# A change to a kernel

A Trainium2 kernel in Tile. Each change is traced through the code before it is run; then its result is given, and at the end why.

## The inputs

From the reference program:

~~~python
D_MODEL = 1024
BATCH = 1
SEQ = 512
DEPTH = 1
D_FF = 2816
MLSTM_HEADS = 4
MLSTM_DQK = 128
MLSTM_DV = 256
MLSTM_CHUNK = 64
CONV_WIDTH = 4
FOX_HEADS = 16
FOX_DH = 64
FOX_BLOCK = 128
N_MOD = 9
EPS = 1e-6
MLSTM_QK = MLSTM_HEADS * MLSTM_DQK
MLSTM_V = MLSTM_HEADS * MLSTM_DV
FOX_W = FOX_HEADS * FOX_DH
MIX_SPLITS = (MLSTM_QK, MLSTM_QK, MLSTM_V, MLSTM_V, MLSTM_HEADS, MLSTM_HEADS, FOX_W, FOX_W, FOX_W, FOX_HEADS, D_MODEL, D_MODEL)
MIX_WIDTH = 2 * MLSTM_QK + 2 * MLSTM_V + 2 * MLSTM_HEADS + 3 * FOX_W + FOX_HEADS + 2 * D_MODEL
kernel_name = "hybrid_mlstm_fox_macaron_adaln"
_drawn_inputs = setup_inputs
def setup_inputs(seed: int = 0) -> dict:
    key = jax.random.key(seed)
    ks = jax.random.split(key, 24)
    f32 = jnp.float32
    L = DEPTH
    D = D_MODEL
    def nrm(k, shape, scale):
        return jax.random.normal(k, shape, f32) * scale
    def gain(k, shape):
        return 1.0 + 0.05 * jax.random.normal(k, shape, f32)
    offs = _mix_offsets()
    b_mix = nrm(ks[9], (L, MIX_WIDTH), 0.02)
    b_mix = b_mix.at[:, offs[5]:offs[6]].add(jnp.linspace(3.0, 6.0, MLSTM_HEADS))
    b_mix = b_mix.at[:, offs[9]:offs[10]].add(jnp.linspace(2.0, 7.0, FOX_HEADS))
    return {
        "x": nrm(ks[0], (BATCH, SEQ, D), 1.0),
        "c": nrm(ks[1], (BATCH, D), 1.0),
        "w_ada": nrm(ks[2], (L, D, N_MOD * D), 0.5 * D ** -0.5),
        "b_ada": nrm(ks[3], (L, N_MOD * D), 0.02),
        "ffn1_norm_g": gain(ks[4], (L, D)),
        "ffn1_w_in": nrm(ks[5], (L, D, 2 * D_FF), D ** -0.5),
        "ffn1_w_out": nrm(ks[6], (L, D_FF, D), D_FF ** -0.5),
        "mix_norm_g": gain(ks[7], (L, D)),
        "w_mix": nrm(ks[8], (L, D, MIX_WIDTH), D ** -0.5),
        "b_mix": b_mix,
        "conv_w": nrm(ks[10], (L, CONV_WIDTH, 2 * MLSTM_QK), CONV_WIDTH ** -0.5),
        "conv_b": nrm(ks[11], (L, 2 * MLSTM_QK), 0.02),
        "mlstm_norm_g": gain(ks[12], (L, MLSTM_HEADS, MLSTM_DV)),
        "fox_q_norm_g": gain(ks[13], (L, FOX_HEADS, FOX_DH)),
        "fox_k_norm_g": gain(ks[14], (L, FOX_HEADS, FOX_DH)),
        "w_branch_a": nrm(ks[15], (L, MLSTM_V, D), MLSTM_V ** -0.5),
        "w_branch_b": nrm(ks[16], (L, FOX_W, D), FOX_W ** -0.5),
        "w_out": nrm(ks[17], (L, D, D), D ** -0.5),
        "ffn2_norm_g": gain(ks[18], (L, D)),
        "ffn2_w_in": nrm(ks[19], (L, D, 2 * D_FF), D ** -0.5),
        "ffn2_w_out": nrm(ks[20], (L, D_FF, D), D_FF ** -0.5),
    }
def setup_inputs(seed=0):
    import zlib
    import numpy as np
    out = dict(_drawn_inputs(seed))
    spreads = {}
    factors = {'b_ada': 3.69,
     'ffn1_norm_g': 7.629,
     'mix_norm_g': 8.0,
     'conv_b': 64.0,
     'mlstm_norm_g': 44.7,
     'fox_q_norm_g': 8.0,
     'fox_k_norm_g': 8.0,
     'ffn2_norm_g': 7.689,
     'conv_w': 3.448}
    for name, (base, spread) in spreads.items():
        noise = np.random.default_rng([zlib.crc32(name.encode()), seed]).standard_normal(out[name].shape)
        drawn = base * np.exp(spread * noise) if base else spread * noise
        out[name] = __import__('jax').numpy.asarray(drawn.astype(out[name].dtype))
    for name, factor in factors.items():
        out[name] = (out[name] * factor).astype(out[name].dtype)
    return out
~~~

## The kernel

This version passes the check below. Parts that the changes do not touch are left out, as marked.

~~~python
from contextlib import ExitStack
import concourse.bass as bass
from concourse import mybir
from concourse.masks import make_identity
F32 = mybir.dt.float32
F32R = mybir.dt.float32r
I32 = mybir.dt.int32
AF = mybir.ActivationFunctionType
ALU = mybir.AluOpType
AX = mybir.AxisListType
PSUM = bass.MemoryType.PSUM
DRAM = bass.MemoryType.DRAM
P = 128
T = 512
NT = 4
D = 1024
NK = 8
FF = 2816
NJ = 22
EPS = 1e-6
# ... lines 21 to 28 stand in the diff
MUL, ADD, SUB, MAX, MIN = ALU.mult, ALU.add, ALU.subtract, ALU.max, ALU.min
class Layer:
    def __init__(self, tc, es, A, out, dbg=None):
        self.tc, self.nc, self.es, self.A, self.out = tc, tc.nc, es, A, out
        self.dbg = dbg or {}
        pool = lambda name, **k: es.enter_context(tc.tile_pool(name=name, **k))
        self.cp = pool("const", bufs=1)
# ... lines 36 to 38 left out
        self.sp = pool("small", bufs=4)
        self.pg = pool("pg", bufs=4, space=PSUM)
        self.pt = pool("pt", bufs=4, space=PSUM)
        self.dp = pool("scr", bufs=1, space=DRAM)
        self.n = 0
    def nm(self, s):
        self.n += 1
        return f"{s}_{self.n}"
# ... lines 47 to 49 left out
    def raw(self, shape, dmas):
        t = self.wp.tile(shape, F32, name=self.nm("raw"), tag="raw", bufs=3)
# ... lines 52 to 54 left out
    def split(self, src, shape):
        nc = self.nc
        hi = self.wp.tile(shape, F32R, name=self.nm("wh"), tag="wh", bufs=4)
        lo = self.wp.tile(shape, F32R, name=self.nm("wl"), tag="wl", bufs=4)
        nc.scalar.activation(hi, src, AF.Copy)
        nc.vector.tensor_tensor(lo, src, hi, op=SUB)
        return hi, lo
    def w_stat(self, w, c0):
        sh = [P, NK, P]
        r = self.raw(sh, [(lambda t: t, w[:, c0:c0 + P].rearrange("(k p) n -> p k n", p=P))])
        return self.split(r, sh)
    def w_mov(self, w, r0, c0):
        sh = [P, 2, 512]
        r = self.raw(sh, [(lambda t: t, w[r0:r0 + 2 * P, c0:c0 + 512].rearrange("(k p) n -> p k n", p=P))])
        return self.split(r, sh)
    def mm3(self, ps, lh, ll, rh, rl, start, stop):
        mm = self.nc.tensor.matmul
        mm(ps, lh, rh, start=start, stop=False)
        mm(ps, lh, rl, start=False, stop=False)
        mm(ps, ll, rh, start=False, stop=stop)
    def gbank(self, shape=(P, 512)):
        return self.pg.tile(list(shape), F32, name=self.nm("g"), tag="g")
    def tbank(self, shape=(P, 512)):
        return self.pt.tile(list(shape), F32, name=self.nm("t"), tag="t")
    def rsqrt(self, v, n):
        nc, sp = self.nc, self.sp
        y = sp.tile([P, n], F32, name=self.nm("rq"), tag=f"rq{n}", bufs=4)
        t = sp.tile([P, n], F32, name=self.nm("rt"), tag=f"rt{n}", bufs=2)
        V = nc.vector
        V.tensor_scalar(y.bitcast(I32), v.bitcast(I32), 1, None, op0=ALU.logical_shift_right)
        V.tensor_scalar(y.bitcast(I32), y.bitcast(I32), -1, 0x5F3759DF, op0=MUL, op1=ADD)
        for _ in range(3):
            if n == 1:
                V.tensor_scalar(t, y, y, v, op0=MUL, op1=MUL)
            else:
                V.tensor_tensor(t, y, y, op=MUL)
                V.tensor_tensor(t, t, v, op=MUL)
            V.tensor_scalar(t, t, -0.5, 1.5, op0=MUL, op1=ADD)
            V.tensor_tensor(y, t, y, op=MUL)
# ... lines 94 to 107 stand in the diff
        put(R_CB, row(A["conv_b"]))
        put(R_QK, row(bm[:, 0:1024]))
        put(R_GG, row(bm[:, GA:GA + 2048]))
        put(R_MG, A["mlstm_norm_g"][0].rearrange("h (r p) -> (h r) p", p=P))
        put(R_FQ, A["fox_q_norm_g"][0].rearrange("(r h) p -> r (h p)", h=2))
        put(R_FK, A["fox_k_norm_g"][0].rearrange("(r h) p -> r (h p)", h=2))
        put(R_OM, row(bm[:, OM:OM + 1024]))
# ... lines 115 to 121 stand in the diff
        nc.gpsimd.memset(self.one, 1.0)
        self.oneR = cp.tile([P, 1], F32R, name="oneR")
        nc.scalar.activation(self.oneR, self.one, AF.Copy)
        self.mod_d = self.dp.tile([9, D], F32, name="mod_d")
# ... lines 126 to 139 stand in the diff
    def x_load(self, src):
        for tb in range(NT):
            for h in range(2):
                self.nc.sync.dma_start(self.x[tb][h], src[tb * P:(tb + 1) * P, h * 512:(h + 1) * 512])
    def u_tiles(self):
        self.uh = [self.up.tile([P, T], F32R, name=self.nm("uh"), tag=f"uh{k}") for k in range(NK)]
        self.ul = [self.up.tile([P, T], F32R, name=self.nm("ul"), tag=f"ul{k}") for k in range(NK)]
    def xnorm(self, tb, pool, in_place=False):
        nc, sp = self.nc, self.sp
        xn = pool.tile([P, 2, 512], F32, name=self.nm("xn"), tag="xn", bufs=2)
        ss = sp.tile([P, 2], F32, name=self.nm("ss"), tag="ss")
        v = sp.tile([P, 1], F32, name=self.nm("v"), tag="v")
        for h in range(2):
            nc.scalar.activation(xn[:, h, :], self.x[tb][h], AF.Square, accum_out=ss[:, h:h + 1])
        nc.vector.tensor_tensor(v, ss[:, 0:1], ss[:, 1:2], op=ADD)
        nc.vector.tensor_scalar(v, v, 1.0 / D, EPS, op0=MUL, op1=ADD)
        r = self.rsqrt(v, 1)
# ... lines 157 to 168 stand in the diff
        self.u_tiles()
        for hf in range(2):
            xn = [self.xnorm(2 * hf + i, pool) for i in range(2)]
            for k2 in range(NK // 2):
                b = self.tbank()
                for kk in range(2):
                    for i in range(2):
                        k = 2 * k2 + kk
                        nc.tensor.transpose(b[:, kk * 256 + i * P:kk * 256 + (i + 1) * P],
                                            xn[i][k // 4][:, k % 4 * P:(k % 4 + 1) * P], self.ident)
                for kk in range(2):
# ... lines 180 to 188 stand in the diff
        nc, A = self.nc, self.A
        acc = pool.tile([P, D], F32, name=self.nm("acc"), tag="xn", bufs=2)
        br = pool.tile([1, D], F32, name=self.nm("br"), tag="xn", bufs=2)
        for k in range(NK):
            r = self.raw([P, D], [(lambda t: t, A["w_ada"][0, k * P:(k + 1) * P, v * D:(v + 1) * D])])
            if k == 0:
                nc.sync.dma_start(br, A["b_ada"][:, v * D:(v + 1) * D])
                nc.vector.tensor_scalar(acc, r, self.ccol[:, 0:1], None, op0=MUL)
            else:
                nc.vector.scalar_tensor_tensor(acc, r, self.ccol[:, k:k + 1], acc, op0=MUL, op1=ADD)
            if k == NK - 1:
                hi, lo = self.split(acc, [P, D])
                for h in range(2):
                    b = bank()
                    s = slice(h * 512, (h + 1) * 512)
                    nc.tensor.matmul(b[0:1, :], self.oneR, hi[:, s], start=True, stop=False)
                    nc.tensor.matmul(b[0:1, :], self.oneR, lo[:, s], start=False, stop=True)
                    nc.vector.tensor_tensor(br[:, s], b[0:1, :], br[:, s], op=ADD)
                nc.sync.dma_start(self.mod_d[v:v + 1, :], br)
            yield
    def mod_cols(self, v, gain):
        nc, sp, cp = self.nc, self.sp, self.cp
        r = sp.tile([16, P], F32, name=self.nm("mr"), tag="mr", bufs=1)
        nc.sync.dma_start(r, self.mod_d[v:v + 2, :].rearrange("v (k p) -> (v k) p", p=P))
        b = self.tbank()
        nc.tensor.transpose(b[:, 0:16], r, self.ident[:16, :16])
        sh = cp.tile([P, NK], F32, name=f"sh{v}")
        G = cp.tile([P, NK], F32, name=f"G{v}")
        nc.vector.tensor_copy(sh, b[:, 0:NK])
        nc.vector.scalar_tensor_tensor(G, b[:, NK:2 * NK], 1.0, gain, op0=ADD, op1=MUL)
# ... lines 219 to 234 left out
    def ffn_in(self, w_in, j0, hp, tp, extra=None):
# ... lines 236 to 242 left out
    def ffn_in_halves(self, w_in, nj, hp, tp):
# ... lines 244 to 246 left out
        for h in range(2):
            for j in range(nj):
                c0, c1 = h * 256, (h + 1) * 256
# ... lines 250 to 252 left out
    def token_gemm(self, lhs, nk, w, half, done, tail=2, extra=None):
        nch = nk // 2
        bank = self.tbank if half == 0 else self.gbank
        ps = [bank() for _ in range(NT)]
        def step(tb, ch, wc):
            for k2 in range(2):
                k = 2 * ch + k2
                lh, ll = lhs(k)
                self.mm3(ps[tb], lh[:, tb * P:(tb + 1) * P], ll[:, tb * P:(tb + 1) * P],
                         wc[0][:, k2, :], wc[1][:, k2, :], k == 0, k == nk - 1)
# ... lines 263 to 269 left out
        for tb in range(NT):
# ... lines 271 to 273 left out
    def residual(self, factor, v, half, tp, final=False, ffn=True):
        nc = self.nc
        g = self.mod_bcast(v, half, tp)
        def done(tb, half, ps):
            s = slice(half * 512, (half + 1) * 512)
            t = tp.tile([P, 512], F32, name=self.nm("rs"), tag="t2", bufs=5 if ffn else 3)
            nc.vector.scalar_tensor_tensor(t, ps, factor, g, op0=MUL, op1=MUL)
            x = self.x[tb][half]
            nc.vector.tensor_tensor(x, x, t, op=ADD)
            if final:
                nc.sync.dma_start(self.out[0, tb * P:(tb + 1) * P, s], x)
        return done
    def start(self, hp, tp):
        nc, A, sp, cp = self.nc, self.A, self.sp, self.cp
# ... lines 288 to 291 left out
        xn = [self.xnorm(tb, tp, True) for tb in range(NT)]
        self.u_tiles()
        NJ0 = 3
        acc_ps = [self.gbank() for _ in range(4)] + [self.tbank() for _ in range(2)]
        cb = self.tbank()
        for k in range(NK):
            col = {}
            a = tp.tile([P, 2, P], F32, name=self.nm("ac"), tag="ac", bufs=2)
            for q in range(2):
# ... lines 301 to 304 left out
                for i in range(4):
                    cc = self.ccol[:, 4 * q + i:4 * q + i + 1]
                    if q + i == 0:
                        nc.vector.tensor_scalar(a, r[:, i], cc, None, op0=MUL)
                    else:
                        nc.vector.scalar_tensor_tensor(a, r[:, i], cc, a, op0=MUL, op1=ADD)
            for v in range(2):
# ... lines 312 to 320 stand in the diff
                                w_in[k * P:(k + 1) * P, i * FF:i * FF + NJ0 * P]) for i in range(2)])
            wh, wl = self.split(wr, sh)
# ... lines 323 to 329 stand in the diff
                    self.mm3(acc_ps[2 * j + i], wh[:, i, s], wl[:, i, s], self.uh[k], self.ul[k], k == 0, k == NK - 1)
        self.x_tiles()
# ... lines 332 to 337 stand in the diff
        w = A["w_mix"][0]
        sh = [P, NK, 96]
        r = self.wp.tile(sh, F32, name="rawg", tag="raw", bufs=3)
        nc.gpsimd.memset(r, 0.0)
        for c, o, n in ((0, IG, 4), (32, FG, 4), (64, FFG, 16)):
            nc.sync.dma_start(r[:, :, c:c + n], w[:, o:o + n].rearrange("(k p) n -> p k n", p=P))
        ps = self.gbank()
        self.gemm_stat(ps, self.split(r, sh), 0, T)
        t = lambda n, p=96: mp.tile([p, T], F32, name=n, tag=n, bufs=1)
        zf, e, l, F = t("gz"), t("ge"), t("gl"), t("gF")
        nc.vector.tensor_scalar(zf, ps[:96, :], self.gbias, None, op0=ADD)
        nc.scalar.activation(e, zf, AF.Abs)
        nc.scalar.activation(e, e, AF.Exp, scale=-1.0)
        nc.scalar.activation(l, e, AF.Ln, bias=1.0)
        nc.vector.scalar_tensor_tensor(l, zf, 0.0, l, op0=MIN, op1=SUB)
        nc.gpsimd.memset(e, 0.0)
        nc.vector.tensor_tensor_scan(F, l, e, 0.0, op0=ADD, op1=ADD)
        fs, M, gm = t("gfs", 4), t("gM", 4), t("ggm", 64)
        nc.gpsimd.memset(gm, 0.0)
        nc.scalar.activation(fs, F[32:36, :], AF.Copy)
        nc.vector.tensor_tensor(gm[0:4, :], zf[0:4, :], fs, op=SUB)
        nc.vector.tensor_tensor_scan(M, gm[0:4, :], gm[0:4, :], 0.0, op0=MAX, op1=MAX)
        nc.vector.tensor_tensor(fs, fs, M, op=ADD)
        nc.scalar.activation(gm[32:36, :], fs, AF.Exp, scale=-1.0)
        b = self.tbank()
        for tb in range(NT):
            nc.tensor.transpose(b[:, tb * 64:(tb + 1) * 64], gm[:, tb * P:(tb + 1) * P], self.ident[:64, :64])
        self.gcol = yp.tile([P, NT, 64], F32, name="gcol")
        nc.vector.tensor_copy(self.gcol, b[:, 0:256].rearrange("p (b c) -> p b c", b=NT))
        af = t("gaf", 80)
        nc.scalar.activation(af[64:80, :], F[64:80, :], AF.Copy, scale=-8.0)
# ... lines 369 to 372 left out
    def qk_conv(self, m, ps, ap, tp):
        nc, ca = self.nc, self.colA
        z = tp.tile([P, T + 4], F32, name=self.nm("cz"), tag="cz", bufs=2)
        y = tp.tile([P, T], F32, name=self.nm("cy"), tag="cy", bufs=2)
        nc.gpsimd.memset(z[:, 0:3], 0.0)
        nc.scalar.activation(z[:, 3:3 + T], ps, AF.Identity, bias=ca[:, R_QK + m:R_QK + m + 1])
        cw = lambda j: ca[:, R_CW + 8 * j + m:R_CW + 8 * j + m + 1]
        nc.vector.tensor_scalar(y, z[:, 0:T], cw(0), ca[:, R_CB + m:R_CB + m + 1], op0=MUL, op1=ADD)
        for j in range(1, 4):
            nc.vector.scalar_tensor_tensor(y, z[:, j:j + T], cw(j), y, op0=MUL, op1=ADD)
        nc.scalar.activation(y, y, AF.Silu)
        hi = ap.tile([P, T], F32R, name=self.nm("qkh"), tag="qk", bufs=16)
        lo = ap.tile([P, T], F32R, name=self.nm("qkl"), tag="qk", bufs=16)
        nc.scalar.activation(hi, y, AF.Copy)
        nc.vector.tensor_tensor(lo, y, hi, op=SUB)
        self.qk[m] = (hi, lo)
    def bias_bcast(self, pieces, ip):
        t = ip.tile([P, 512], F32, name=self.nm("bb"), tag="bb", bufs=1)
        c = 0
        for o, n in pieces:
            self.nc.sync.dma_start(t[:, c:c + n], self.A["b_mix"][0:1, o:o + n].to_broadcast([P, n]))
            c += n
# ... lines 395 to 415 stand in the diff
        vt = []
        for i in range(2):
            pair = [ap.tile([P, NT, 258], F32R, name=self.nm("vm"), tag="vm", bufs=6) for _ in range(2)]
            nc.scalar.activation(pair[0][:, :, 256:258], self.onz, AF.Copy)
            nc.scalar.activation(pair[1][:, :, 256:258], self.onz, AF.Copy, scale=0.0)
            vt.append(pair)
        def done(tb, ps):
            f = ip.tile([P, 512], F32, name=self.nm("vf"), tag="t2", bufs=3)
            nc.vector.tensor_tensor(f, ps, bb, op=ADD)
            for i in range(2):
                hi, lo = vt[i]
                s = slice(i * 256, (i + 1) * 256)
                nc.scalar.activation(hi[:, tb, 0:256], f[:, s], AF.Copy)
                nc.vector.tensor_tensor(lo[:, tb, 0:256], f[:, s], hi[:, tb, 0:256], op=SUB)
        def mk(ch):
            def make():
# ... lines 432 to 443 stand in the diff
        b4 = lambda t: t.rearrange("p (b t) -> p b t", b=NT)
        nc.gpsimd.tensor_tensor(b4(Mm), b4(Mb), self.maskM[:, None, :].to_broadcast([P, NT, P]), op=ADD)
        W = ip.tile([P, 1280], F32, name=self.nm("W"), tag="p6", bufs=5)
        Wh = ip.tile([P, 1280], F32R, name=self.nm("Wh"), tag="p6", bufs=5)
        Wl = ip.tile([P, 1280], F32R, name=self.nm("Wl"), tag="p6", bufs=5)
        for sb in range(NT):
            c0 = sb * P
            w = T - c0
            wd = max(w, 256)
            ps = self.tbank()
            s = slice(c0, c0 + P)
            self.mm3(ps[:, T - wd:], kh[:, s], kl[:, s], qh[:, T - wd:], ql[:, T - wd:], True, True)
            g = self.gcol[:, sb, h:h + 1]
            o = W_OFF[sb]
            nc.scalar.activation(W[:, o:o + P], Mm[:, s], AF.Exp, scale=-1.0, bias=g)
            if w > P:
                nc.scalar.activation(W[:, o + P:o + w], Mb[:, c0 + P:], AF.Exp, scale=-1.0, bias=g)
            ws = slice(o, o + w)
# ... lines 462 to 467 stand in the diff
            if tb % 2 == 0:
                h2 = ip.tile([P, 2, 256], F32, name=self.nm("hn"), tag="tok", bufs=4)
            ps = self.tbank()
            for sb in range(tb + 1):
                o = W_OFF[sb] + (tb - sb) * P
                self.mm3(ps[:, :258], Wh[:, o:o + P], Wl[:, o:o + P], vh[:, sb, :], vl[:, sb, :], sb == 0, sb == tb)
            d = sp.tile([P, 1], F32, name=self.nm("d"), tag="d", bufs=4)
            nc.vector.tensor_scalar(d, ps[:, 256:257], -1.0, self.gcol[:, tb, 32 + h:33 + h], op0=MUL, op1=MAX)
            nc.vector.tensor_tensor(d, d, ps[:, 256:257], op=MAX)
            nc.vector.reciprocal(d, d)
            hn = h2[:, tb % 2, :]
            nc.vector.tensor_scalar(hn, ps[:, 0:256], d, None, op0=MUL)
            j = ip.tile([P, 256], F32, name=self.nm("hj"), tag="t2", bufs=3)
            nc.scalar.activation(j, hn, AF.Square, accum_out=ss[:, tb:tb + 1])
            hs.append(hn)
        v = sp.tile([P, NT], F32, name=self.nm("hv"), tag="hv", bufs=2)
# ... lines 484 to 492 stand in the diff
        tok = [ip.tile([P, 512], F32, name=self.nm("tk"), tag="tok", bufs=4) for _ in range(NT)]
        ss = sp.tile([P, NT, 8], F32, name=self.nm("fs"), tag="fs", bufs=2)
        def done(tb, ps):
            nc.vector.tensor_tensor(tok[tb], ps, bb, op=ADD)
            j = ip.tile([P, 512], F32, name=self.nm("fj"), tag="t2", bufs=3)
            nc.scalar.activation(j, tok[tb], AF.Square)
            nc.vector.tensor_reduce(ss[:, tb, :], j.rearrange("p (h d) -> p h d", h=8), AX.X, ADD)
        def mk(ch):
            def make():
                sh = [P, 2, 512]
                rows = w[ch * 256:(ch + 1) * 256]
                r = self.raw(sh, [(lambda t, i=i: t[:, :, i * 256:(i + 1) * 256],
                                   rows[:, c + o:c + o + 256].rearrange("(k p) n -> p k n", p=P))
                                  for i, c in enumerate((QF, KF))])
# ... lines 507 to 534 stand in the diff
            f = ip.tile([P, 256], F32, name=self.nm("vg"), tag="t2", bufs=3)
            nc.vector.tensor_tensor(f, ps[:, :256], bv[:, :256], op=ADD)
            for pr in range(2):
                f2 = f[:, pr * P:(pr + 1) * P].rearrange("p (h d) -> p h d", h=2)
                nc.scalar.activation(vt[pr][:, tb, :, 0:64], f2, AF.Copy)
                nc.gpsimd.tensor_tensor(vt[pr][:, tb, :, 64:P], f2, vt[pr][:, tb, :, 0:64], op=SUB)
        def mkv(ch):
            def make():
                sh = [P, 4, 256]
                r = self.raw(sh, [(lambda t: t, w[ch * 512:(ch + 1) * 512, VF + o:VF + o + 256]
                                   .rearrange("(k p) n -> p k n", p=P))])
# ... lines 546 to 558 stand in the diff
        Am = ip.tile([P, T], F32, name=self.nm("Am"), tag="bc", bufs=4)
        b4 = lambda t: t.rearrange("p (b t) -> p b t", b=NT)
        nc.gpsimd.tensor_tensor(b4(Am), b4(A0), self.maskF[:, None, :].to_broadcast([P, NT, P]), op=ADD)
        S = ip.tile([P, 1280], F32, name=self.nm("S"), tag="p6", bufs=5)
        mn = sp.tile([P, NT, 2], F32, name=self.nm("mn"), tag="mn", bufs=4)
        sm = sp.tile([P, NT], F32, name=self.nm("sm"), tag="sm", bufs=4)
        for qb in range(NT):
            w = max(256, (qb + 1) * P)
            s = slice(qb * P, (qb + 1) * P)
            ps = self.tbank()
            self.mm3(ps[:, :w], qh[rows, s], ql[rows, s], kh[rows, :w], kl[rows, :w], True, True)
            o = P_OFF[qb]
            nc.vector.tensor_tensor_reduce(out=S[:, o + qb * P:o + (qb + 1) * P], in0=ps[:, s], in1=Am[:, s],
                                           scale=-0.125, scalar=3e38, op0=ADD, op1=MIN, accum_out=mn[:, qb, 0:1])
            m = mn[:, qb, 0:1]
            if qb:
                nc.vector.tensor_tensor_reduce(out=S[:, o:o + qb * P], in0=ps[:, :qb * P], in1=A0[:, :qb * P],
                                               scale=-0.125, scalar=m, op0=ADD, op1=MIN, accum_out=mn[:, qb, 1:2])
# ... lines 577 to 586 stand in the diff
        nc.scalar.activation(Pl[:, 512:640], self.ident, AF.Copy, scale=0.0)
        def evac(b, n, o):
            nc.scalar.activation(Ph[:, o:o + n], b[:, :n], AF.Copy)
            nc.vector.tensor_tensor(Pl[:, o:o + n], b[:, :n], Ph[:, o:o + n], op=SUB)
        tr = lambda b, c, qb, kb: nc.tensor.transpose(b[:, c:c + P], S[:, P_OFF[qb] + kb * P:P_OFF[qb] + (kb + 1) * P], self.ident)
        b = self.tbank()
        for qb in range(NT):
            tr(b, qb * P, qb, 0)
        evac(b, 512, 0)
        b = self.tbank()
        tr(b, 0, 3, 3)
        for qb in range(1, NT):
            tr(b, qb * P, qb, 1)
        evac(b, 512, 640)
        b = self.tbank()
# ... lines 602 to 607 stand in the diff
        for kb, o, q0 in blk:
            for Px in (Ph, Pl):
                n += 1
                nc.tensor.matmul(po[:, q0:], vt[pr][:, kb, i % 2, :], Px[:, o:o + T - q0], start=n == 1, stop=n == 8)
        tmp = ip.tile([P, T], F32, name=self.nm("yt"), tag="t2", bufs=3)
        ot = slice(64 - hb, 128 - hb)
        nc.scalar.activation(tmp[rows, :], po[ot, :], AF.Copy)
        nc.vector.tensor_tensor(self.yb[2 * g + pr][rows, :], po[rows, :], tmp[rows, :], op=ADD)
# ... lines 616 to 622 stand in the diff
        ht = ip.tile([P, NT, P], F32, name=self.nm("ht"), tag="tok", bufs=4)
        nc.sync.dma_start(ht, self.h_d[:, m * P:(m + 1) * P].rearrange("(b p) n -> p b n", p=P))
        b = self.tbank()
        for tb in range(NT):
            nc.tensor.transpose(b[:, tb * P:(tb + 1) * P], ht[:, tb, :], self.ident)
# ... lines 628 to 633 stand in the diff
        self.gemm_stat(ps, self.w_stat(A["w_mix"][0], (GA, GB)[i] + m * P), 0, T)
        sg = bp.tile([P, T], F32, name=self.nm("sg"), tag="sg", bufs=2)
        nc.scalar.activation(sg, ps, AF.Sigmoid, bias=self.colA[:, R_GG + 8 * i + m:R_GG + 8 * i + m + 1])
        ps = self.gbank()
        wh, wl = self.w_stat(A[("w_branch_a", "w_branch_b")[i]][0], m * P)
        for k in range(NK):
            self.mm3(ps, wh[:, k, :], wl[:, k, :], self.y[k][0], self.y[k][1], k == 0, k == NK - 1)
        dst = sg if dst is None else dst
        nc.vector.tensor_tensor(dst, ps, sg, op=MUL)
        return dst
    def split_y(self, ys, bp):
        nc = self.nc
        self.y = []
        for y in ys:
            hi = bp.tile([P, T], F32R, name=self.nm("yh"), tag="yh", bufs=8)
            lo = bp.tile([P, T], F32R, name=self.nm("yl"), tag="yl", bufs=8)
            nc.scalar.activation(hi, y, AF.Copy)
            nc.vector.tensor_tensor(lo, y, hi, op=SUB)
            self.y.append((hi, lo))
    def run(self):
        nc, tc, A = self.nc, self.tc, self.A
        gain = lambda r: self.colA[:, r:r + NK]
        self.x_d = self.dp.tile([T, D], F32, name="x_d")
        self.h_d = self.dp.tile([T, D], F32, name="h_d")
        with tc.tile_pool(name="f1t", bufs=1) as tp:
            self.consts(tp)
            with tc.tile_pool(name="f1h", bufs=1) as hp:
                self.h_tiles(hp)
                j0 = self.start(hp, tp)
                ada = (s for v in (2, 3, 4) for s in self.ada_row(v, tp, self.gbank))
# ... lines 664 to 684 left out
            for k in range(NK):
                self.dump(f"u2_{k}", self.uh[k].bitcast(F32))
        ys = ExitStack()
        yp = ys.enter_context(tc.tile_pool(name="y", bufs=1))
        self.ya = [None] * NK
        self.yb = [self.xp.tile([P, T], F32, name=f"yb{m}", tag=f"x{m}") for m in range(NK)]
        self.qk = [None] * 8
        w_mix = A["w_mix"][0]
        with tc.tile_pool(name="gates", bufs=1) as mp:
            ws = [self.w_stat(w_mix, m * P) for m in range(4)]
            pp = [self.gbank() for _ in range(4)]
            for h in range(2):
                for m in range(4):
                    self.gemm_stat(pp[m], ws[m], h * 256, (h + 1) * 256)
            for m in range(4):
                self.qk_conv(m, pp[m], yp, mp)
            self.gates(mp, yp)
            for m in range(4, 8):
                ps = self.gbank()
                self.gemm_stat(ps, self.w_stat(w_mix, m * P), 0, T)
                self.qk_conv(m, ps, yp, mp)
        with tc.tile_pool(name="att", bufs=1) as ip:
            self.maskM = ip.tile([P, P], F32, name="maskM")
            self.maskF = ip.tile([P, P], F32, name="maskF")
            for t, fill, sgn in ((self.maskM, BIG, 1), (self.maskF, -BIG, -1)):
                nc.gpsimd.memset(t, 0.0)
                nc.gpsimd.affine_select(t, t, pattern=[[sgn, P]], compare_op=ALU.is_ge, fill=fill,
                                        base=0, channel_multiplier=-sgn)
            self.onz = ip.tile([P, NT, 2], F32, name="onz")
            nc.gpsimd.memset(self.onz[:, :, 0:1], 1.0)
# ... lines 715 to 736 stand in the diff
        with tc.tile_pool(name="br", bufs=1) as bp:
            self.mh = [bp.tile([P, T], F32R, name=f"mh{m}") for m in range(NK)]
            self.ml = [bp.tile([P, T], F32R, name=f"ml{m}") for m in range(NK)]
            self.split_y(self.ya, bp)
            ta = []
            for m in range(NK):
                ta.append(self.branch(m, 0, bp, yp.tile([P, T], F32, name=self.nm("ta"), tag="qk", bufs=16)))
            self.split_y(self.yb, bp)
            for m in range(NK):
                t = self.branch(m, 1, bp, None)
                nc.gpsimd.tensor_tensor(t, t, ta[m], op=ADD)
                nc.scalar.activation(self.mh[m], t, AF.Copy)
                nc.vector.tensor_tensor(self.ml[m], t, self.mh[m], op=SUB)
# ... lines 750 to 752 left out
            self.token_gemm(lhs, NK, A["w_out"][0], 0, self.residual(1.0, 5, 0, bp, ffn=False))
            G3, sh3 = self.mod_cols(6, gain(R_N3))
            self.token_gemm(lhs, NK, A["w_out"][0], 1, self.residual(1.0, 5, 1, bp, ffn=False))
        ys.close()
        with tc.tile_pool(name="f2t", bufs=1) as tp, tc.tile_pool(name="f2h", bufs=1) as hp:
            self.norm_phase(tp, G3, sh3)
            for k in range(NK):
                self.dump(f"u3_{k}", self.uh[k].bitcast(F32))
            self.h_tiles(hp)
            self.ffn_in_halves(A["ffn2_w_in"][0], 2, hp, tp)
            self.ffn_in(A["ffn2_w_in"][0], 2, hp, tp)
            lhs = lambda k: (self.hh[k], self.hl[k])
            self.token_gemm(lhs, NJ, A["ffn2_w_out"][0], 0, self.residual(0.5, 8, 0, tp, True))
# ... lines 766 to 769 left out
def hybrid_layer_kernel(tc, A, out, dbg=None):
    with ExitStack() as es:
        Layer(tc, es, A, out, dbg).run()
def kernel(**inputs):
# ... lines 774 to 778 left out
    arrays, A = {}, {}
    for name in _INS:
        a = np.ascontiguousarray(inputs[name])
        arrays[f"in_{name}_dram"] = a
        A[name] = nc.dram_tensor(f"in_{name}_dram", a.shape, mybir.dt.from_np(a.dtype), kind="ExternalInput").ap()
# ... lines 784 to 788 left out
~~~

## The check

Each version is built for the chip and then run in the instruction-level simulator with its race detector on. The run must end, and the outputs must be finite and agree with the reference within bounds. A version can fail by a data race, a semaphore race, a deadlock, NaN or inf, wrong values, a read of memory that it has not written, or a refusal by the build. The simulator fills memory that was never written with NaN and refuses most reads of bytes that still belong to an earlier tile. Tile gives a tile its slot at its first write; tiles of one tag take their slots in the order in which the code first writes them, while other ready work may be reordered; a deadlock over slots is found when the kernel is built. The race detector takes semaphore waits and drains, with what follows from them, as order. Queue order serves between TensorE's matmuls and transposes, except in the row-tile case below; on another engine it does not order a compute instruction's write after an earlier compute instruction's read, whatever the distance. It also counts as data races, when nothing orders them, two engines on one PSUM bank and 32-partition quadrant, reads included; two matmuls from different row tiles of one tiling mode into one bank and quadrant; and two Pool instructions in which different Q7 cores both read or both write the same 16 partitions, the cores being counted from each operand's start partition. A wait on an engine's compute instruction covers its earlier compute instructions. Most reads of SBUF or PSUM bytes last written under another tensor's name are refused, padding included.

## Change 1, to the kernel above

~~~diff
--- before.py
+++ after.py
@@ -21,8 +21,8 @@
 BIG = 1e30
 QM, KM, VM, OM, IG, FG, QF, KF, VF, FFG, GA, GB = (
     0, 512, 1024, 2048, 3072, 3076, 3080, 4104, 5128, 6152, 6168, 7192)
-R_C, R_N1, R_N2, R_N3, R_CW, R_CB, R_QK, R_GG, R_MG, R_FQ, R_FK, R_OM = (
-    0, 8, 16, 24, 32, 64, 72, 80, 96, 104, 112, 120)
+R_N2, R_N3, R_CW, R_CB, R_QK, R_GG, R_MG, R_FQ, R_FK, R_OM = 0, 8, 16, 48, 56, 64, 80, 88, 96, 104
+NROW = 112
 W_OFF = (0, 512, 896, 1152)
 P_OFF = (0, 128, 384, 768)
 PT_OFF = (0, 768, 1152, 512)
@@ -94,14 +94,13 @@
         return y
     def consts(self, tp):
         nc, cp, A = self.nc, self.cp, self.A
+        row = lambda ap: ap.rearrange("o (r p) -> (o r) p", p=P)
+        bm = A["b_mix"]
+        self.rowsC = tp.tile([32, P], F32, name="rowsC")
+        for r, ap in ((0, row(A["c"])), (8, row(A["ffn1_norm_g"])), (16, row(A["b_ada"][:, 0:2048]))):
+            nc.scalar.dma_start(self.rowsC[r:r + ap.shape[0], :], ap)
         self.rowsA = tp.tile([P, P], F32, name="rowsA")
-        row = lambda ap: ap.rearrange("o (r p) -> (o r) p", p=P)
-        put = lambda r, ap: nc.scalar.dma_start(self.rowsA[r:r + ap.shape[0], :], ap)
-        bm = A["b_mix"]
-        put(R_C, row(A["c"]))
-        put(R_N1, row(A["ffn1_norm_g"]))
-        self.rowsB = tp.tile([16, P], F32, name="rowsB")
-        nc.scalar.dma_start(self.rowsB, row(A["b_ada"][:, 0:2048]))
+        put = lambda r, ap: nc.gpsimd.dma_start(self.rowsA[r:r + ap.shape[0], :], ap)
         put(R_N2, row(A["mix_norm_g"]))
         put(R_N3, row(A["ffn2_norm_g"]))
         put(R_CW, A["conv_w"][0].rearrange("j (m p) -> (j m) p", p=P))
@@ -115,7 +114,7 @@
         self.gbias = cp.tile([96, 1], F32, name="gbias")
         nc.gpsimd.memset(self.gbias, 0.0)
         for r, o, n in ((0, IG, 4), (32, FG, 4), (64, FFG, 16)):
-            nc.scalar.dma_start(self.gbias[r:r + n, :], bm[0, o:o + n].unsqueeze(1))
+            nc.gpsimd.dma_start(self.gbias[r:r + n, :], bm[0, o:o + n].unsqueeze(1))
         self.ident = cp.tile([P, P], F32, name="ident")
         make_identity(nc, self.ident)
         self.one = cp.tile([P, 1], F32, name="one")
@@ -126,14 +125,17 @@
     def cols(self):
         nc, cp = self.nc, self.cp
         b = self.tbank()
-        nc.tensor.transpose(b[:, 0:P], self.rowsA, self.ident)
-        self.colA = cp.tile([P, P], F32, name="colA")
-        nc.vector.tensor_copy(self.colA, b[:, 0:P])
-        nc.tensor.transpose(b[:, P:P + 16], self.rowsB, self.ident[:16, :16])
-        self.colB = cp.tile([P, 16], F32, name="colB")
-        nc.vector.tensor_copy(self.colB, b[:, P:P + 16])
+        nc.tensor.transpose(b[:, 0:32], self.rowsC, self.ident[:32, :32])
+        self.colC = cp.tile([P, 32], F32, name="colC")
+        nc.vector.tensor_copy(self.colC, b[:, 0:32])
         self.ccol = cp.tile([P, NK], F32, name="ccol")
-        nc.scalar.activation(self.ccol, self.colA[:, R_C:R_C + NK], AF.Silu)
+        nc.scalar.activation(self.ccol, b[:, 0:NK], AF.Silu)
+    def cols_rest(self):
+        nc, cp = self.nc, self.cp
+        b = self.tbank()
+        nc.tensor.transpose(b[:, 0:NROW], self.rowsA[:NROW, :], self.ident[:NROW, :NROW])
+        self.colA = cp.tile([P, NROW], F32, name="colA")
+        nc.vector.tensor_copy(self.colA, b[:, 0:NROW])
     def x_tiles(self):
         self.x = [[self.xp.tile([P, 512], F32, name=self.nm("x"), tag=f"x{2 * tb + h}") for h in range(2)]
                   for tb in range(NT)]
@@ -157,12 +159,15 @@
         for h in range(2):
             nc.vector.tensor_scalar(self.x[tb][h] if in_place else xn[:, h, :], self.x[tb][h], r, None, op0=MUL)
         return self.x[tb] if in_place else [xn[:, h, :] for h in range(2)]
-    def u_from(self, ps, k, c0, w, G, sh, pool):
+    def u_from(self, ps, k, c0, w, G, sh, pool, start=False):
         nc = self.nc
         uf = pool.tile([P, 512], F32, name=self.nm("uf"), tag="t2", bufs=5)
-        nc.vector.tensor_scalar(uf[:, :w], ps, G, sh, op0=MUL, op1=ADD)
+        if start:
+            nc.scalar.activation(uf[:, :w], ps, AF.Identity, scale=G, bias=sh)
+        else:
+            nc.vector.tensor_scalar(uf[:, :w], ps, G, sh, op0=MUL, op1=ADD)
         nc.scalar.activation(self.uh[k][:, c0:c0 + w], ps, AF.Identity, scale=G, bias=sh)
-        (nc.gpsimd if k % 2 else nc.vector).tensor_tensor(
+        (nc.gpsimd if k % 2 or start else nc.vector).tensor_tensor(
             self.ul[k][:, c0:c0 + w], uf[:, :w], self.uh[k][:, c0:c0 + w], op=SUB)
     def norm_phase(self, pool, G, sh):
         nc = self.nc
@@ -180,9 +185,9 @@
                     k = 2 * k2 + kk
                     self.u_from(b[:, kk * 256:(kk + 1) * 256], k, hf * 256, 256,
                                 G[:, k:k + 1], sh[:, k:k + 1], pool)
-    def gemm_stat(self, ps, w, c0, c1):
+    def gemm_stat(self, ps, w, c0, c1, ks=range(NK)):
         wh, wl = w
-        for k in range(NK):
+        for k in ks:
             self.mm3(ps[:wh.shape[2], c0:c1], wh[:, k, :], wl[:, k, :],
                      self.uh[k][:, c0:c1], self.ul[k][:, c0:c1], k == 0, k == NK - 1)
     def ada_row(self, v, pool, bank):
@@ -312,9 +317,9 @@
                 c = cb[:, 2 * k + v:2 * k + v + 1]
                 nc.tensor.matmul(c, a[:, v, :], self.one, start=True, stop=True)
                 m = sp.tile([P, 1], F32, name=self.nm("m"), tag="m", bufs=4)
-                nc.vector.tensor_tensor(m, c, self.colB[:, v * NK + k:v * NK + k + 1], op=ADD)
+                nc.vector.tensor_tensor(m, c, self.colC[:, 16 + v * NK + k:17 + v * NK + k], op=ADD)
                 if v:
-                    nc.vector.scalar_tensor_tensor(m, m, 1.0, self.colA[:, R_N1 + k:R_N1 + k + 1], op0=ADD, op1=MUL)
+                    nc.vector.scalar_tensor_tensor(m, m, 1.0, self.colC[:, 8 + k:9 + k], op0=ADD, op1=MUL)
                 col[v] = m
             sh = [P, 2, NJ0 * P]
             wr = self.raw(sh, [(lambda t, i=i: t[:, i, :],
@@ -323,7 +328,7 @@
             b = self.tbank()
             for tb in range(NT):
                 nc.tensor.transpose(b[:, tb * P:(tb + 1) * P], xn[tb][k // 4][:, k % 4 * P:(k % 4 + 1) * P], self.ident)
-            self.u_from(b, k, 0, T, col[1], col[0], tp)
+            self.u_from(b, k, 0, T, col[1], col[0], tp, True)
             for j in range(NJ0):
                 for i in range(2):
                     s = slice(j * P, (j + 1) * P)
@@ -332,6 +337,7 @@
         self.x_load(A["x"][0])
         for j in range(NJ0):
             self.ffn_h(acc_ps[2 * j], acc_ps[2 * j + 1], j, 0, T, hp, tp)
+        self.cols_rest()
         return NJ0
     def gates(self, mp, yp):
         nc, A, cp = self.nc, self.A, self.cp
@@ -395,21 +401,18 @@
         return t
     def u_gemm_tokens(self, chunks, width, done):
         ps = [self.gbank() for _ in range(NT)]
-        def step(tb, c):
-            wh, wl, k0, n = c
-            for i in range(n):
-                k = k0 + i
+        for n, make in enumerate(chunks):
+            wh, wl, k0, cnt = make()
+            for tb in range(NT):
                 s = slice(tb * P, (tb + 1) * P)
-                self.mm3(ps[tb][:, :width], self.uh[k][:, s], self.ul[k][:, s], wh[:, i, :], wl[:, i, :],
-                         k == 0, k == NK - 1)
-        for make in chunks[:-1]:
-            c = make()
-            for tb in range(NT):
-                step(tb, c)
-        c = chunks[-1]()
-        for tb in range(NT):
-            step(tb, c)
-            done(tb, ps[tb])
+                for i in range(cnt):
+                    k = k0 + i
+                    self.mm3(ps[tb][:, :width], self.uh[k][:, s], self.ul[k][:, s], wh[:, i, :], wl[:, i, :],
+                             k == 0, k == NK - 1)
+                if n == len(chunks) - 1:
+                    done(tb, ps[tb])
+                if tb % 2:
+                    yield
     def v_mlstm(self, half, ap, ip):
         nc, w = self.nc, self.A["w_mix"][0]
         bb = self.bias_bcast([(VM + half * 512, 512)], ip)
@@ -432,12 +435,11 @@
                 wh, wl = self.w_mov(w, ch * 256, VM + half * 512)
                 return wh, wl, 2 * ch, 2
             return make
-        self.u_gemm_tokens([mk(c) for c in range(4)], 512, done)
-        return vt
-    def mlstm(self, h, vt, ap, ip):
+        self.vt[2 * half:2 * half + 2] = vt
+        yield from self.u_gemm_tokens([mk(c) for c in range(4)], 512, done)
+    def mlstm_w(self, h, ip):
         nc, sp = self.nc, self.sp
         (qh, ql), (kh, kl) = self.qk[h], self.qk[4 + h]
-        vh, vl = vt
         Mb = ip.tile([P, T], F32, name=self.nm("Mb"), tag="bc", bufs=4)
         nc.sync.dma_start(Mb, self.M_d[h:h + 1, :].to_broadcast([P, T]))
         Mm = ip.tile([P, T], F32, name=self.nm("Mm"), tag="bc", bufs=4)
@@ -462,6 +464,10 @@
             nc.vector.scalar_tensor_tensor(W[:, ws], ps[:, c0:], float(P) ** -0.5, W[:, ws], op0=MUL, op1=MUL)
             nc.scalar.activation(Wh[:, ws], W[:, ws], AF.Copy)
             nc.vector.tensor_tensor(Wl[:, ws], W[:, ws], Wh[:, ws], op=SUB)
+        self.W[h] = (Wh, Wl)
+    def mlstm_h(self, h, ip):
+        nc, sp = self.nc, self.sp
+        (Wh, Wl), (vh, vl) = self.W[h], self.vt[h]
         ss = sp.tile([P, NT], F32, name=self.nm("hs"), tag="hs", bufs=2)
         hs = []
         for tb in range(NT):
@@ -484,9 +490,9 @@
         nc.vector.tensor_scalar(v, ss, 1.0 / 256, EPS, op0=MUL, op1=ADD)
         r = self.rsqrt(v, NT)
         for tb in range(NT):
-            nc.gpsimd.tensor_scalar(hs[tb], hs[tb], r[:, tb:tb + 1], None, op0=MUL)
+            nc.vector.tensor_scalar(hs[tb], hs[tb], r[:, tb:tb + 1], None, op0=MUL)
             nc.sync.dma_start(self.h_d[tb * P:(tb + 1) * P, h * 256:(h + 1) * 256], hs[tb])
-    def fox_qkv(self, g, ap, ip):
+    def fox_qkv(self, g, ip):
         nc, sp, w = self.nc, self.sp, self.A["w_mix"][0]
         o = g * 256
         bb = self.bias_bcast([(QF + o, 256), (KF + o, 256)], ip)
@@ -507,28 +513,13 @@
                 wh, wl = self.split(r, sh)
                 return wh, wl, 2 * ch, 2
             return make
-        self.u_gemm_tokens([mk(c) for c in range(4)], 512, done)
+        yield from self.u_gemm_tokens([mk(c) for c in range(4)], 512, done)
         v = sp.tile([P, NT * 8], F32, name=self.nm("fv"), tag="fv", bufs=2)
         nc.vector.tensor_scalar(v, ss.rearrange("p b h -> p (b h)"), 1.0 / 64, EPS, op0=MUL, op1=ADD)
         r = self.rsqrt(v, NT * 8)
         for tb in range(NT):
             t3 = tok[tb].rearrange("p (h d) -> p h d", h=8)
             nc.gpsimd.tensor_tensor(t3, t3, r[:, tb * 8:(tb + 1) * 8].unsqueeze(2).to_broadcast([P, 8, 64]), op=MUL)
-        qk = []
-        for pr in range(2):
-            d = []
-            for i, R in ((0, R_FQ), (1, R_FK)):
-                c = i * 256 + pr * P
-                b = self.tbank()
-                for tb in range(NT):
-                    nc.tensor.transpose(b[:, tb * P:(tb + 1) * P], tok[tb][:, c:c + P], self.ident)
-                gc = self.colA[:, R + 2 * g + pr:R + 2 * g + pr + 1]
-                hi = ap.tile([P, T], F32R, name=self.nm("fh"), tag="qk", bufs=16)
-                lo = ap.tile([P, T], F32R, name=self.nm("fl"), tag="qk", bufs=16)
-                nc.scalar.activation(hi, b, AF.Copy, scale=gc)
-                nc.vector.scalar_tensor_tensor(lo, b, gc, hi, op0=MUL, op1=SUB)
-                d.append((hi, lo))
-            qk.append(d)
         bv = self.bias_bcast([(VF + o, 256)], ip)
         vt = [ip.tile([P, NT, 2, P], F32R, name=self.nm("fvt"), tag="vm", bufs=6) for _ in range(2)]
         def donev(tb, ps):
@@ -546,13 +537,32 @@
                 wh, wl = self.split(r, sh)
                 return wh, wl, 4 * ch, 4
             return make
-        self.u_gemm_tokens([mkv(c) for c in range(2)], 256, donev)
-        return qk, vt
-    def fox_head(self, g, i, qk, vt, ip):
+        self.fx[g] = (tok, vt)
+        yield from self.u_gemm_tokens([mkv(c) for c in range(2)], 256, donev)
+    def fox_t(self, g, ap):
+        nc = self.nc
+        tok, vt = self.fx[g]
+        qk = []
+        for pr in range(2):
+            d = []
+            for i, R in ((0, R_FQ), (1, R_FK)):
+                c = i * 256 + pr * P
+                b = self.tbank()
+                for tb in range(NT):
+                    nc.tensor.transpose(b[:, tb * P:(tb + 1) * P], tok[tb][:, c:c + P], self.ident)
+                gc = self.colA[:, R + 2 * g + pr:R + 2 * g + pr + 1]
+                hi = ap.tile([P, T], F32R, name=self.nm("fh"), tag="qk", bufs=16)
+                lo = ap.tile([P, T], F32R, name=self.nm("fl"), tag="qk", bufs=16)
+                nc.scalar.activation(hi, b, AF.Copy, scale=gc)
+                nc.vector.scalar_tensor_tensor(lo, b, gc, hi, op0=MUL, op1=SUB)
+                d.append((hi, lo))
+            qk.append(d)
+        self.fx[g] = (qk, vt)
+    def fox_s(self, h, ip):
         nc, sp = self.nc, self.sp
-        h = 4 * g + i
+        g, i = h // 4, h % 4
         pr, hb = i // 2, (i % 2) * 64
-        (qh, ql), (kh, kl) = qk[pr]
+        (qh, ql), (kh, kl) = self.fx[g][0][pr]
         rows = slice(hb, hb + 64)
         A0 = ip.tile([P, T], F32, name=self.nm("A0"), tag="bc", bufs=4)
         nc.sync.dma_start(A0, self.A_d[h:h + 1, :].to_broadcast([P, T]))
@@ -577,10 +587,14 @@
                 m = mn[:, qb, 1:2]
             ws = slice(o, o + (qb + 1) * P)
             nc.scalar.activation(S[:, ws], S[:, ws], AF.Exp, scale=-1.0, bias=m, accum_out=sm[:, qb:qb + 1])
+        self.S[h] = (S, sm)
+    def fox_p(self, h, ip):
+        nc = self.nc
+        S, sm = self.S[h]
         nc.vector.reciprocal(sm, sm)
         for qb in range(NT):
             ws = slice(P_OFF[qb], P_OFF[qb] + (qb + 1) * P)
-            nc.gpsimd.tensor_scalar(S[:, ws], S[:, ws], sm[:, qb:qb + 1], None, op0=MUL)
+            nc.vector.tensor_scalar(S[:, ws], S[:, ws], sm[:, qb:qb + 1], None, op0=MUL)
         Ph = ip.tile([P, 1408], F32R, name=self.nm("Ph"), tag="p6", bufs=5)
         Pl = ip.tile([P, 1408], F32R, name=self.nm("Pl"), tag="p6", bufs=5)
         nc.scalar.activation(Ph[:, 512:640], self.ident, AF.Copy, scale=0.0)
@@ -602,6 +616,14 @@
         for qb in range(2, NT):
             tr(b, (qb - 2) * P, qb, 2)
         evac(b, 256, 1152)
+        self.S[h] = (Ph, Pl)
+    def fox_o(self, h, ip):
+        nc = self.nc
+        g, i = h // 4, h % 4
+        pr, hb = i // 2, (i % 2) * 64
+        rows = slice(hb, hb + 64)
+        vt = self.fx[g][1]
+        Ph, Pl = self.S[h]
         po = self.tbank()
         blk = ((0, 0, 0), (1, 768, P), (2, 1152, 256), (3, 512, 256))
         n = 0
@@ -616,7 +638,10 @@
     def y_a(self, m, ap, ip):
         nc = self.nc
         ps = self.gbank()
-        self.gemm_stat(ps, self.w_stat(self.A["w_mix"][0], OM + m * P), 0, T)
+        w = self.w_stat(self.A["w_mix"][0], OM + m * P)
+        self.gemm_stat(ps, w, 0, T, range(0, 4))
+        yield
+        self.gemm_stat(ps, w, 0, T, range(4, 8))
         th = ip.tile([P, T], F32, name=self.nm("th"), tag="t2", bufs=3)
         nc.scalar.activation(th, ps, AF.Tanh, scale=0.5, bias=self.hom[:, m:m + 1])
         nc.gpsimd.tensor_scalar(th, th, 0.5, 0.5, op0=MUL, op1=ADD)
@@ -628,6 +653,7 @@
         ya = ap.tile([P, T], F32, name=self.nm("ya"), tag="qk", bufs=16)
         nc.vector.scalar_tensor_tensor(ya, b, self.colA[:, R_MG + m:R_MG + m + 1], th, op0=MUL, op1=MUL)
         self.ya[m] = ya
+        yield
     def branch(self, m, i, bp, dst):
         nc, A = self.nc, self.A
         ps = self.gbank()
@@ -715,22 +741,32 @@
             nc.gpsimd.memset(self.onz[:, :, 1:2], 0.0)
             self.hom = ip.tile([P, NK], F32, name="hom")
             nc.vector.tensor_scalar(self.hom, self.colA[:, R_OM:R_OM + NK], 0.5, None, op0=MUL)
-            va = self.v_mlstm(0, ip, ip)
-            self.mlstm(0, va[0], yp, ip)
-            self.mlstm(1, va[1], yp, ip)
-            vb = self.v_mlstm(1, ip, ip)
-            self.mlstm(2, vb[0], yp, ip)
-            self.mlstm(3, vb[1], yp, ip)
-            nxt = self.fox_qkv(0, yp, ip)
-            for g in range(4):
-                cur = nxt
-                for i in range(4):
-                    self.fox_head(g, i, *cur, ip)
-                if g < 3:
-                    nxt = self.fox_qkv(g + 1, yp, ip)
-                else:
-                    for m in range(NK):
-                        self.y_a(m, yp, ip)
+            self.vt, self.W, self.fx, self.S = [None] * 4, {}, {}, {}
+            def advance(gen, n):
+                for _ in range(n):
+                    next(gen, None)
+            advance(self.v_mlstm(0, ip, ip), 99)
+            for h0, n, fill in ((0, 2, self.v_mlstm(1, ip, ip)), (2, 3, self.fox_qkv(0, ip))):
+                for f, h in ((self.mlstm_w, h0), (self.mlstm_w, h0 + 1), (self.mlstm_h, h0), (self.mlstm_h, h0 + 1)):
+                    f(h, ip)
+                    advance(fill, n)
+                advance(fill, 99)
+            for n in range(18):
+                if n % 4 == 0 and n < 16:
+                    advance(fill, 99)
+                    g = n // 4
+                    self.fox_t(g, yp)
+                    fill = self.fox_qkv(g + 1, ip) if g < 3 else (s for m in range(NK) for s in self.y_a(m, yp, ip))
+                if 1 <= n < 17:
+                    self.fox_p(n - 1, ip)
+                    advance(fill, 1)
+                if n >= 2:
+                    self.fox_o(n - 2, ip)
+                    advance(fill, 1)
+                if n < 16:
+                    self.fox_s(n, ip)
+                    advance(fill, 1)
+            advance(fill, 99)
             for m in range(NK):
                 self.dump(f"ya_{m}", self.ya[m])
                 self.dump(f"yb_{m}", self.yb[m])
~~~

### Trace

1. The diff, hunk by hunk.
   - Constants: the `R_*` rows are renumbered, with `NROW = 112`.
   - `consts`: new `rowsC` [32, 128]; `rowsA` and `gbias` loads move to the gpsimd queue.
   - `cols` / `cols_rest`: `colC` [128, 32] early, `colA` [128, 112] at the end of `start`. `ccol` is now read from PSUM.
   - `u_from`: with `start`, `uf` is written by scalar and the subtraction runs on gpsimd. `gemm_stat` gains `ks`.
   - `start`: shift and gain columns come from `colC`.
   - `u_gemm_tokens`, `v_mlstm`, `fox_qkv`, `y_a` become generators.
   - `mlstm` splits into `mlstm_w` and `mlstm_h`. The fox head splits into `fox_s`, `fox_p`, `fox_o`; `fox_t` is taken out of `fox_qkv`. Two gpsimd scalings move to vector.
   - `run`: generators are advanced between stages. Among the tags touched: "p6" (5), "vm" (6), "tok" (4), "t2" (3), "bc" (4), PSUM "g" (4) and "t" (4).

2. Row map. R_N2 0–7, R_N3 8–15, R_CW 16–47 (4·8 rows), R_CB 48–55, R_QK 56–63, R_GG 64–79, R_MG 80–87, R_FQ 88–95, R_FK 96–103, R_OM 104–111. All 112 rows are put and `self.rowsA[:NROW, :]` reads only those. `rowsC` gets 8 + 8 + 16 = 32 rows. In `start`, `8 + k` is the norm gain and `16 + v * NK + k` reaches 31 at v=1, k=7. No unwritten row is read.

3. Is `colA` read before `cols_rest`? The printed `start` code now uses `colC` and `ccol` only, and `cols_rest` is called before `return NJ0`. `gain(R_N3)`, `qk_conv` and `hom` come later. In the startup, "t" holds two `acc_ps` banks, `cb`, and one rotating `b`: four. `cols_rest` asks after the `ffn_h` calls have been traced, so banks come free. Scalar and vector both read `b` in `cols`, and Tile serialises same-bank pairs of two engines.

4. New operands. `nc.scalar.activation(uf[:, :w], ps, AF.Identity, scale=G, bias=sh)` reads PSUM and [P, 1] columns, which ScalarE may. The gpsimd subtraction reads `uf`, `uh` and writes `ul`, all SBUF, so the Trainium skill's PSUM rule that GpSimd cannot touch PSUM is kept. The two moved `tensor_scalar` instructions act on SBUF.

5. "p6", five slots. `mlstm_w(0)` takes W, Wh, Wl; `mlstm_w(1)` takes two more and reuses W0's slot, whose last reader is in `mlstm_w(0)`. In the fox loop, at `fox_p(n-1)` the live tiles are S(n-1), Ph(n-2), Pl(n-2) plus the new Ph, Pl: five. `fox_o(n-2)` follows and frees two before `fox_s(n)`. The count fits on first, middle and last trips.

6. "vm", six slots. `v_mlstm(0)` holds four tiles. The first `next` on `v_mlstm(1)` comes after `mlstm_w(0)` and issues the `onz` copies into four new tiles; the third and fourth need slots of head 0, read in `mlstm_h(0)` later in the text. Does `mlstm_h(0)` depend on those copies? It reads `self.W[0]`, `self.vt[0]` and `self.gcol`, and its other tags are "t", "tok", "t2" and some in the pool "small". The fill's `done` calls come only in chunk 3, at yields 7 and 8. With n=2 per stage, these are traced after `mlstm_h(1)`. Ready work can go past the waiting copies, so this one drains.

7. "tok", four slots. Its users are `h2` (two tiles per `mlstm_h`), `tok` (four per `fox_qkv`) and `ht`. Trips for `(2, 3, self.fox_qkv(0, ip))`: `if tb % 2: yield` gives two yields a chunk.
   - After `mlstm_w(2)`: yields 1–3, chunks 0 and half of 1.
   - After `mlstm_w(3)`: yields 4–6, through chunk 2.
   - After `mlstm_h(2)`: yields 7–9. Chunk 3 is yields 7 and 8, and there `if n == len(chunks) - 1: done(tb, ps[tb])` runs for tb 0..3.
   - Then `mlstm_h(3)` is traced.
   
   So first writes under the tag go: two `hn` of head 2, `tok[0..3]` by `nc.vector.tensor_tensor(tok[tb], ps, bb, op=ADD)`, then two `hn` of head 3 by `nc.vector.tensor_scalar(hn, ps[:, 0:256], d, ...)`.

8. When do the four `tok` tiles end? They are scaled in place in `fox_qkv`, but last read in `fox_t(0)`: `nc.tensor.transpose(b[:, tb * P:(tb + 1) * P], tok[tb][:, c:c + P], self.ident)`. That call stands at n=0 of the later loop. Heads 0 to 2 release their `hn` tiles after their stores, so `tok[0..3]` do get all four slots. Both `hn` tiles of head 3 then need a `tok` slot, which only `fox_t(0)` can give back.

9. Could the scheduler run `fox_t(0)` ahead of the blocked `hn` writes, as in step 6? `fox_t` needs `b = self.tbank()`, tag "t", four banks. Tiles of one tag are first written in code order, so its bank follows the four `ps = self.tbank()` of `mlstm_h(3)`, tb 0..3. Each of those is read by `nc.vector.tensor_scalar(hn, ps[:, 0:256], d, None, op0=MUL)`, which writes `hn`: tb 0 and 1 the first blocked tile, tb 2 and 3 the second. None of the four can be released, and `fox_qkv` takes only `gbank`s between. The fifth "t" bank never comes free.

10. The cycle is therefore: `hn` of head 3 waits for a `tok` slot; the slot waits for transposes in `fox_t(0)`; those wait for a "t" bank; all four banks wait for `hn` of head 3. No order of ready work breaks it, since both tags keep first-write order. In the version before, `mlstm(3)` was complete before `fox_qkv(0)` was called, so the `hn` tiles preceded the `tok` tiles.

11. Remaining places. For g ≥ 1, `fox_t(g)` reads its `tok` before `fox_qkv(g + 1)` writes new ones, and no `hn` intervenes. `ht` in `y_a` starts after `fox_t(3)`. The `fox_qkv` vt tiles live until `fox_o(4g+3)`, at most two groups of two at once; six slots hold them. `y_a` holds one `gbank` over a yield. These close.

12. Weighing: the row map, columns and operands hold, "p6" and "vm" drain, and one cycle through "tok" and PSUM tag "t" does not depend on timing. It is expected when the schedule is made, before any simulated value exists. The forecast is a deadlock over slots found at build, at `mlstm_h(3)` against `fox_t(0)`.

Verdict before the run: it deadlocks (chance of passing: 4 in 100).

### Result

The version deadlocked.

~~~text
DeadlockException: Deadlock detected!
Tile A0_937_5226 (needed by I-5227, InstDMACopy from kernel.py::568) is waiting for a slot of tag 'bc' of pool 'att' (bufs=4); all of that tag's slots are held by A0_888_4997, A0_915_5102, Am_889_4999, Am_916_5104.
Tile hn_852_4769 (needed by I-4778, InstTensorScalarPtr from kernel.py::485) is waiting for a slot of tag 'tok' of pool 'att' (bufs=4); all of that tag's slots are held by tk_786_4426, tk_787_4427, tk_788_4428, tk_789_4429.
Tile bb_897_5031 (needed by I-5032, InstDMACopy from kernel.py::399) is waiting for a slot of tag 'bb' of pool 'att' (bufs=1); all of that tag's slots are held by bb_841_4730.
Tile t_876_4961 (needed by I-4962, InstMatmult from kernel.py::552) is waiting for a slot of tag 't' of pool 'pt' (bufs=4); all of that tag's slots are held by t_853_4770, t_856_4781, t_860_4796, t_863_4813.
Tile g_903_5039 (needed by I-5050, InstMatmult from kernel.py::72) is waiting for a slot of tag 'g' of pool 'pg' (bufs=4); all of that tag's slots are held by g_844_4734, g_845_4735, g_846_4736, g_847_4737.
Tile wh_980_5425 (needed by I-5427, InstActivation from kernel.py::59) is waiting for a slot of tag 'wh' of pool 'w' (bufs=4); all of that tag's slots are held by wh_908_5046, wh_925_5139, wh_935_5210, wh_952_5303.
Tile raw_1030_5708 (needed by I-5709, InstDMACopy from kernel.py::53) is waiting for a slot of tag 'raw' of pool 'w' (bufs=3); all of that tag's slots are held by raw_1016_5631, raw_979_5423, raw_982_5477.
If the tiles on a line above must be live at the same time, raise bufs= for their tag or give some of them another tag.
  line 821, in kernel: with tile.TileContext(nc) as tc:
~~~

## Trying a fix

Steps 7 to 10 found it. The message's hn_852_4769 is head 3's `hn`, shut out of tag 'tok' by tk_786 to tk_789, while t_876_4961 at line 552 is `fox_t(0)` shut out of tag 't' by four older banks. The trip count 3 places `done` before `mlstm_h(3, ip)`; it must come after.

~~~diff
--- before.py
+++ after.py
@@ -747,5 +747,5 @@
                     next(gen, None)
             advance(self.v_mlstm(0, ip, ip), 99)
-            for h0, n, fill in ((0, 2, self.v_mlstm(1, ip, ip)), (2, 3, self.fox_qkv(0, ip))):
+            for h0, n, fill in ((0, 2, self.v_mlstm(1, ip, ip)), (2, 2, self.fox_qkv(0, ip))):
                 for f, h in ((self.mlstm_w, h0), (self.mlstm_w, h0 + 1), (self.mlstm_h, h0), (self.mlstm_h, h0 + 1)):
                     f(h, ip)
~~~

With two advances a stage, yield 6 ends chunk 2 before `mlstm_h(3, ip)`, and chunk 3 writes `tok[0..3]` only after head 3's `hn`. These tiles leave through their stores, so all four slots come free without `fox_t(0)`. No tile or space is added. The 'bc', 'bb', 'g', 'wh' and 'raw' lines belong to later work and should go too. The remaining risk is a race or wrong value in the pipelined part, which no run has reached; that risk is modest. Chance of passing: 85 in 100.

The patched version passed the check.

The run confirms that the schedule now closes and the outputs agree; the patched version was not run on a chip. The patch cures the fault: head 3's `hn` tiles come before `tok[0..3]` in code order. It gives up the third advance per stage in `fox_qkv(0)`, whose value product now follows `mlstm_h(3)` in one piece. Another place to mend is the tag of `h2` in `mlstm_h`. No run tested the other hunks alone.

## Why change 1 failed

Tiles of one tag take their slots in the order of their first writes; the section on the check states this, and the message prints the holders. Where no other slot of the tag can come free, a slot taken early is therefore safe only if its last reader does not need something that only work still waiting for that tag can release. Before the change, `mlstm(3)` was complete before `fox_qkv(0)` was called, which protected the shared tag.

On a chip. The build stops while the instructions are being ordered, so no program exists and nothing reaches a chip.

The trace in hindsight. Steps 7 to 9 decided it and hold against the code and the run.

Step 3 rested partly on left-out lines: the body of `ffn_h` and parts of `start`. The patched version keeps the hunks that steps 2 to 6 and 11 closed and passes, which settles those doubts for the check. The trace named no second fault, and the run of the patched version showed none.

To carry over. When a change reorders stages that share a pool tag, as by interleaving a generator with them, list the first writes of that tag in code order and find each tile's last reader. Then check whether that reader needs a bank, a slot or a result that only a stage still waiting on the tag can give.
